# A change to a kernel

A Trainium2 kernel in raw Bass. Each change is traced through the code before it is run; then its result is given, and at the end why.

## The inputs

From the reference program:

~~~python
D_MODEL = 1024
BATCH = 1
SEQ = 1024
DEPTH = 1
MIX_WIDTH = D_MODEL
PLE_DIM = 256
DA_WIDTH = MIX_WIDTH // 2
DA_HEADS = 4
DA_V_DIM = DA_WIDTH // DA_HEADS
DA_HEAD_DIM = DA_V_DIM // 2
ROT_DIM = DA_HEAD_DIM // 4
ROPE_THETA = 500000.0
Q_BLOCK = 128
HG_WIDTH = MIX_WIDTH - DA_WIDTH
HG_HEADS = 4
HG_KEY_DIM = HG_WIDTH // HG_HEADS
HG_VAL_DIM = HG_WIDTH // HG_HEADS
CHUNK = 64
D_FF = 2816
CONV_WIDTH = 3
EPS = 1e-6
IN_SPLIT_SIZES = (
    DA_HEADS * 2 * DA_HEAD_DIM,
    DA_HEADS * 2 * DA_HEAD_DIM,
    DA_HEADS * DA_V_DIM,
    HG_HEADS * HG_KEY_DIM,
    HG_HEADS * HG_KEY_DIM,
    HG_HEADS * HG_KEY_DIM,
    HG_HEADS * HG_VAL_DIM,
    HG_HEADS * HG_VAL_DIM,
)
IN_COLS = sum(IN_SPLIT_SIZES)
IN_SPLIT_POINTS = tuple(int(c) for c in np.cumsum(IN_SPLIT_SIZES)[:-1])
HEAD_DIM = 64
CONV_HEADS = 4
ATTN_HEADS = 8
SGU_HEADS = 4
CONV_W = CONV_HEADS * HEAD_DIM
ATTN_W = ATTN_HEADS * HEAD_DIM
SGU_W = SGU_HEADS * HEAD_DIM
D_MIX = CONV_W + ATTN_W + SGU_W
def setup_inputs(seed=0):
    out = dict(first_inputs(seed))
    for name, value in second_inputs(seed + 1).items():
        if name != "x":
            out[name + "_2"] = value
    return out
def setup_inputs(seed=0):
    import zlib
    import numpy as np
    out = dict(_drawn_inputs(seed))
    spreads = {}
    factors = {'lam_q1': 64.0,
     'hg_lb_gamma': 3.104,
     'ffn_conv_b': 5.149,
     'norm_ple_g': 6.537,
     'q_norm_g_2': 5.144,
     'k_norm_g_2': 7.132,
     'sgu_norm_g_2': 6.376,
     'sgu_b_2': 4.696,
     'norm3_g_2': 36.358}
    for name, (base, spread) in spreads.items():
        noise = np.random.default_rng([zlib.crc32(name.encode()), seed]).standard_normal(out[name].shape)
        drawn = base * np.exp(spread * noise) if base else spread * noise
        out[name] = jnp.asarray(drawn.astype(out[name].dtype))
    for name, factor in factors.items():
        out[name] = (out[name] * factor).astype(out[name].dtype)
    return out
~~~

## The kernel

This version passes the check below. Parts that the changes do not touch are left out, as marked.

~~~python
import itertools
from contextlib import ExitStack
import numpy as np
import concourse.bass as bass
from concourse import mybir
F32 = mybir.dt.float32
F32R = mybir.dt.float32r
I32 = mybir.dt.int32
ALU = mybir.AluOpType
ACT = mybir.ActivationFunctionType
AX_X = mybir.AxisListType.X
P = 128
T = 1024
HALF = 512
# ... lines 15 to 19 left out
HEADS = 4
LEVELS = 7
# ... lines 22 to 42 left out
U_DA = 0
U_HG = U_DA + 3 * HEADS
U_OUT = U_HG + 5 * HEADS
# ... lines 46 to 66 left out
SPREAD = tuple(range(N_DA, N_HG + HEADS - 1))
# ... lines 68 to 91 left out
class Plan:
    def __init__(self, turn, n_pairs, depths, prior, orders):
# ... lines 94 to 108 left out
        self.index = {kind: n for n, kind in enumerate(self.kinds)}
        self.depth_of = {m: jj for ms in self.groups for jj, m in enumerate(ms)}
        self.group_of = {m: g for g, ms in enumerate(self.groups) for m in ms}
        self.slot = [[o for first, o in orders if n >= first][-1][n % 4] for n in range(self.entries)]
        self.before = [max([m for m in range(n) if self.slot[m] == self.slot[n]], default=None)
# ... lines 114 to 120 left out
        for g, ms in enumerate(self.groups):
# ... lines 122 to 152 left out
        for ms in self.groups:
            for jj, m in enumerate(ms):
# ... lines 155 to 160 left out
    def place(self, e):
        return self.slot[e - self.entry0]
# ... lines 163 to 188 left out
def half_no(u, hf):
    return 2 * u + hf + 1
# ... lines 191 to 193 left out
def filling(u0, n, slots, nk=KT, first=0, end=None):
    steps = [(u, hf, k) for u in range(u0, u0 + n) for hf in range(2) for k in range(nk)][first:end]
    return [steps[i * len(steps) // slots:(i + 1) * len(steps) // slots] for i in range(slots)]
def finished(slot, nk=KT):
    return [(u, hf) for u, hf, k in slot if k == nk - 1]
def da_fill(h):
    return (U_DA + 3 * h + 4, 3) if h + 1 < HEADS else (U_HG + 1, 2)
# ... lines 201 to 210 left out
def hg_fill(h):
    return (U_HG + 5 * (h + 1), 3)
def hg_slots(h):
    steps = filling(*hg_fill(h), 1)[0]
    counts = (5, 6, 3, 3, 2, 3, 2, 4, 2, 1, 2, 1, 2, 3, 2, 2, 2, 3)
    slots = [[steps.pop(0) for _ in range(n)] for n in counts]
    return slots
def out_fill():
    steps = filling(U_OUT, KT, 1, HEADS, 0, 51)[0]
    counts = (2, 5, 4, 3, 3, 3, 3, 3, 3, 3, 3, 3, 2, 3, 2, 2, 2, 2)
    return [[steps.pop(0) for _ in range(n)] for n in counts]
def out_bank(j, hf):
    return 6 + hf if j % 2 and j < 6 else hf
def out_tail():
    return [filling(U_OUT, KT, 1, HEADS, a, b)[0] for a, b in ((51, 55), (55, 60), (60, 64))]
# ... lines 226 to 235 left out
def bass_two_blocks(nc, io):
    ctx = ExitStack()
    with ctx:
        def at(name, cols, off, dt=F32, parts=P):
            shape = [parts, *cols] if isinstance(cols, tuple) else [parts, cols]
            return nc.alloc_sbuf_tensor_at(name, shape, dt, offset=SBUF_BASE + off)
        def sem(name):
            return ctx.enter_context(nc.semaphore(name))
        KB = 1024
# ... lines 245 to 268 left out
        rsm = at("rsm", P, SM_END + 256)
        guard = at("guard", P, SM_END + 256 + 512)
        one = cst[:, 0:1]
        invf = cst[:, 4:5]
        lower_rows, upper_rows = cst[:, 72:104], cst[:, 56:88]
        heads = (cst[:, 24:56], cst[:, 8:40])
        S0 = 64 * KB
# ... lines 276 to 281 stand in the diff
        mg_lo = [at(f"mg_lo{k}", T, S0 + o * KB, F32R) for k, o in enumerate((4, 32, 48, 24))]
        dq = [at("dq_even", (2, T), S0), at("dq_odd", (2, T), 144 * KB)]
        dqs = [[at(f"dqs{m}_even", T, (152 + 4 * m) * KB, F32R) for m in range(2)],
               [at(f"dqs{m}_odd", T, TMP + 8256 + 4096 * m, F32R) for m in range(2)]]
        dkk = [[at(f"dkk{m}_even", T, S0 + (53 + 4 * m) * KB, F32R) for m in range(2)],
# ... lines 287 to 308 left out
        hv = at("hv", T, S0 + 12 * KB)
# ... lines 310 to 318 left out
        hmask = at("hmask", (LEVELS, P), TMP + 8256, I32)
# ... lines 320 to 351 left out
        p_raw = [at(f"p_raw{k}", T, S0 + o * KB) for k, o in enumerate((32, 56))]
        e_hi = at("e_hi", (PT, T), S0 + 40 * KB, F32R)
        e_lo_ = [at(f"e_lo_{k}", T, S0 + o * KB, F32R) for k, o in enumerate((32, 56))]
# ... lines 355 to 359 left out
        class Operands:
            def __init__(self, name, places, squares, ring_at, stage_at, raw_at, sum_at):
                self.comb = [[at(f"{name}_comb{n}{j}", (4, HALF), pl[n] * KB, F32R) for n in range(2)]
                             for j, pl in enumerate(places)]
                self.stage = [at(f"{name}_stage{j}", (4, HALF), pl[1] * KB) for j, pl in enumerate(places)]
                self.lower = [[at(f"{name}_lower{n}{j}", T, pl[2 + n] * KB, F32R) for n in range(2)]
                              for j, pl in enumerate(places)]
                self.first = [[at(f"{name}_first{n}{j}", HALF, pl[4 + n] * KB, F32R) for n in range(2)]
                              for j, pl in enumerate(places)]
                self.square = [at(f"{name}_square{t}", T, squares[t] * KB) for t in range(2)]
                self.ring = [[at(f"{name}_ring{n}{r}", (3, HALF), o[n] * KB, F32R) for n in range(2)]
                             for r, o in enumerate(ring_at)]
                self.wait_ = [at(f"{name}_wait{r}", (3, HALF), o * KB) for r, o in enumerate(stage_at)]
                self.raw = [quarter] + [[at(f"{name}_raw{jj}{i}", HALF, o * KB)[:, :] for i, o in enumerate(os)]
                                        for jj, os in enumerate(raw_at)]
                self.sums = [asum, chunk] + [at(f"{name}_sum{jj}", HALF, o * KB) for jj, o in enumerate(sum_at)]
# ... lines 376 to 397 left out
        def last_first(of):
            if of is of1:
# ... lines 400 to 411 left out
        pieces = (slice(0, HALF), slice(HALF, HALF + HALF // 2), slice(HALF + HALF // 2, T))
        def ring(tile, r):
            return tile[:, r // 2, r % 2 * HALF:(r % 2 + 1) * HALF]
        ps = ctx.enter_context(nc.psum_tensor("ps", [P, 8, HALF], F32))
        def banks(a, n=2):
            return ps[:, a:a + n, :].rearrange("p a b -> p (a b)")
        gate_row, conv, upper = banks(5), banks(5), ps[:, 7, :]
# ... lines 419 to 422 left out
        factors = nc.dram_tensor("factors", (len(SPREAD), KT, P), F32, kind="Internal").ap()
# ... lines 424 to 428 left out
        w_split = sem("w_split")
        acc_full = sem("acc_full")
        acc_free = sem("acc_free")
        x_in = [sem(f"x_in{k}") for k in range(KT)]
# ... lines 433 to 445 left out
        fac_in = sem("fac_in")
# ... lines 447 to 450 left out
        dve_step = sem("dve_step")
# ... lines 452 to 487 left out
        decayed = sem("decayed")
# ... lines 489 to 561 left out
        def _(sp_):
            for k in range(KT):
                sp_.dma_start(x[:, k, :], io["x"][:, k, :]).then_inc(x_in[k], 16)
# ... lines 565 to 568 left out
            def load_mix(u):
                sp_.wait_ge(w_split, u - 1)
# ... lines 571 to 573 left out
            for n, order in enumerate((2, 0, 1)):
# ... lines 575 to 582 left out
            sp_.wait_ge(acc_free, half_no(U_DA, 1))
# ... lines 584 to 586 left out
            def swap_rows(h, i):
                t = 1 - i
                sp_.wait_ge(acc_free, half_no(U_DA + 3 * h + i, 1))
# ... lines 590 to 598 left out
            def pad_queries(h):
                sp_.wait_ge(qk_high, 4 * h + 4)
                sp_.wait_ge(scored, 2 * KT * h)
                for m in range(2):
                    r = slice(64 * m, 64 * m + 64)
                    sp_.dma_start(dqz[m][r, :].bitcast(F32), dqs[h % 2][m][r, :].bitcast(F32)).then_inc(z_in, 16)
            def spread_factors(n):
                i = SPREAD.index(n)
                sp_.wait_ge(st_inv, n + 1)
                sp_.dma_start(factors[i], rsm[0:P:16, :]).then_inc(fac_out, 16)
                sp_.wait_ge(fac_out, 16 * (i + 1))
                sp_.wait_ge(mix_ready, i)
                if i >= HEADS:
                    sp_.wait_ge(decayed, 14 * (i - HEADS + 1))
                sp_.dma_start((spread_g if i >= HEADS else spread)[:, :], factors[i].rearrange("(o c) t -> o (c t)", o=1).to_broadcast([P, T])
                              ).then_inc(fac_in, 16)
            sp_.wait_ge(swap_dma, 64)
            for u in range(5, 7):
                load_mix(u)
            for h in range(1, HEADS):
                swap_rows(h, 0)
                load_mix(U_DA + 3 * h + 4)
# ... lines 621 to 627 left out
            def weights(name, u0, n, cols=(T, T), first=0, skip=0):
                src = io[name]
                def load(i, s, u):
                    sp_.wait_ge(w_split, u - 1)
# ... lines 632 to 637 left out
            def load_quarter(ff, name, q, i):
                if q == 0 and i % 2 and ff.turn == 0:
                    sp_.wait_ge(w_split, U_OUT)
                elif q == 0:
                    sp_.wait_ge(w_split, (U_PLE, U_PLE2)[ff.turn] - 1 + i // 2)
# ... lines 643 to 655 left out
            for u in range(U_HG + 4, U_OUT):
                if u > U_HG + 5 and (u - U_HG) % 5 == 1:
                    spread_factors(N_HG + (u - U_HG) // 5 - 2)
                load_mix(u)
            for k in range(2 * KT):
                u = U_OUT + k
                sp_.wait_ge(w_split, u - 1)
# ... lines 663 to 665 left out
                if k == 1:
                    sp_.wait_ge(acc_full, half_no(U_OUT - 1, 1))
                if 1 <= k <= KT:
                    sp_.dma_start(xpart[k - 1][:, :], io["x"][:, KORD[k - 1], :]).then_inc(x_in[k - 1], 16)
# ... lines 670 to 735 left out
            def feed_forward_weights(ff, of, first, second, p_name, emb_name, u0):
# ... lines 737 to 762 left out
                for g, ms in enumerate(ff.groups):
                    for at_ in range(7):
                        load_block(ff, of, 7 * g + at_ + 4)
                        i = {0: 3, 2: 0, 3: 2, 5: 1}.get(at_)
                        if i is not None and g + 1 < len(ff.groups):
# ... lines 768 to 776 left out
            def spread_qk_factors(p):
# ... lines 778 to 781 left out
                for t in range(2):
                    for hh in range(2):
                        src = qk_factors[p - 1, :, 2 * t + hh, :].rearrange("(o r) c -> o r c", o=1)
                        sp_.dma_start(spread_qk[64 * hh:64 * hh + 64, t, :].rearrange("p (r c) -> p r c", r=4),
                                      src.to_broadcast([64, 4, T // 4])).then_inc(qk_fac_in, 16)
            for u in range(U_SB, U_OUT2):
# ... lines 788 to 790 left out
                sp_.wait_ge(w_split, u - 1)
# ... lines 792 to 799 left out
        def _(pool):
# ... lines 801 to 809 left out
            def split(u0, n, cols=(T, T)):
                def one_unit(u, s, turn, high_there, calm=None):
                    if not high_there:
# ... lines 813 to 815 left out
                        pool.wait_ge(acc_full, half_no(u - 2, 1))
                        nc.gpsimd.tensor_tensor(w_hi[:, s, 0:cols[s]], w_raw[:, s, 0:cols[s]],
                                                zero.to_broadcast([P, cols[s]]), ALU.add).then_inc(w_hi_done, 1)
# ... lines 819 to 821 left out
                    nc.gpsimd.tensor_tensor(w_lo[:, s, 0:cols[s]], w_raw[:, s, 0:cols[s]],
                                            w_hi[:, s, 0:cols[s]].bitcast(F32), ALU.subtract).then_inc(w_split, 1)
# ... lines 824 to 830 left out
            def split_ahead(u):
                s = u % 2
                pool.wait_ge(w_in[s], 16 * (u // 2 + 1))
                pool.wait_ge(acc_full, half_no(u - 2, 1))
# ... lines 835 to 837 left out
                nc.gpsimd.tensor_tensor(w_lo[:, s, :], w_raw[:, s, :], w_hi[:, s, :].bitcast(F32),
                                        ALU.subtract).then_inc(w_split, 1)
# ... lines 840 to 846 left out
            def lows_and_sums(ff, u0, cols, q):
                for u in range(u0, u0 + KT):
                    s = u % 2
                    pool.wait_ge(w_hi_done, u + 1)
                    nc.gpsimd.tensor_tensor(w_lo[:, s, 0:cols], w_raw[:, s, 0:cols],
                                            w_hi[:, s, 0:cols].bitcast(F32), ALU.subtract).then_inc(w_split, 1)
# ... lines 853 to 861 left out
            def feed_forward(ff, of, u0):
                tt = nc.gpsimd.tensor_tensor
                def unit_low(u):
                    pool.wait_ge(w_hi_done, u + 1)
                    tt(w_lo[:, u % 2, :], w_raw[:, u % 2, :], w_hi[:, u % 2, :].bitcast(F32),
                       ALU.subtract).then_inc(w_split, 1)
# ... lines 868 to 946 left out
            def first_low(u, hi, lo):
                pool.wait_ge(w_hi_done, u + 1)
                nc.gpsimd.tensor_tensor(lo, w_raw[:, u % 2, :], hi.bitcast(F32), ALU.subtract).then_inc(w_split, 1)
            pool.wait_ge(w_split, 1)
# ... lines 951 to 956 left out
            pool.wait_ge(w_split, U_OUT)
# ... lines 958 to 969 left out
        def _(pe):
            mm = nc.tensor.matmul
            def k_step(u, hf, k, s, hi, lo, nk, bank=None, free=None, at_=None):
                bank = hf if bank is None else bank
                n = k if at_ is None else at_
                if n == 0 and hf == 0:
                    pe.wait_ge(w_split, u + 1)
                if n == 0 and free is not None:
                    pe.wait_ge(acc_free, free)
                elif n == 0 and bank == hf and not (isinstance(u, int) and half_no(u, hf) <= 2):
                    pe.wait_ge(acc_free, half_no(u, hf) - 2)
# ... lines 981 to 985 left out
                if n == nk - 1:
                    last.then_inc(acc_full, 1)
# ... lines 988 to 996 left out
            def fill_out(slot):
                for u, hf, k in slot:
# ... lines 999 to 1004 left out
                    if k == 0:
                        if hf == 0:
                            pe.wait_ge(w_split, u + 1)
                        pe.wait_ge(acc_free, half_no(u, hf) - (4 if 0 < j < 7 else 2))
# ... lines 1009 to 1014 left out
                    if k == HEADS - 1:
                        last.then_inc(acc_full, 1)
            def gated_half(u, hf, k):
                if k == 0 and hf == 0:
                    pe.wait_ge(w_split, u + 1)
                if k == 0:
                    pe.wait_ge(acc_free, half_no(u, hf) - (4 if u > U_OUTH else 2))
# ... lines 1022 to 1027 left out
                if k == HEADS - 1:
                    last.then_inc(acc_full, 1)
# ... lines 1030 to 1169 left out
            def feed_forward(ff, of, u_last, n_stat, ss_count):
                t0 = T_ALL * ff.turn
                for first, end in ((0, 2), (2, 3)):
                    for i in range(4):
# ... lines 1174 to 1176 left out
                        if first == 0:
                            pe.wait_ge(e_lo, ff.entry(0, i) + 1)
                            if i in (0, 2):
                                pe.wait_ge(acc_free, half_no(u_last - 1, i // 2))
# ... lines 1181 to 1189 left out
                if ff.turn == 0:
                    pe.wait_ge(acc_free, half_no(u_last, 1))
# ... lines 1192 to 1197 left out
                for q in range(1, ff.n_pairs):
                    for i in range(7):
                        product(ff, of, q, i)
                        if q == 1 and i == 0 and ff.turn:
                            pe.wait_ge(acc_free, half_no(u_last, 1))
# ... lines 1203 to 1208 left out
            def first_steps(u, k, free=None):
# ... lines 1210 to 1221 left out
                pe.wait_ge(w_split, u + 1)
                for hf in range(2):
                    pair(hf, 2)
            def third_step(hf, k):
# ... lines 1226 to 1230 left out
                if k == KT - 1:
                    last.then_inc(acc_full, 1)
# ... lines 1233 to 1249 left out
            pe.wait_ge(w_split, U_DA + 3)
# ... lines 1251 to 1291 left out
            def values_turned(h):
                pe.wait_ge(acc_free, half_no(U_DA + 3 * h + 2, 1))
# ... lines 1294 to 1300 left out
            for h in range(HEADS):
                slots = da_slots(h)
# ... lines 1303 to 1335 left out
            for h in range(HEADS):
                u = U_HG + 5 * h
                slots = hg_slots(h) if h + 1 < HEADS else out_fill()
# ... lines 1339 to 1347 left out
                pe.wait_ge(acc_free, half_no(u + 3, 1))
# ... lines 1349 to 1392 left out
                if h + 1 == HEADS:
                    pe.wait_ge(acc_free, half_no(U_OUT + 5, 1))
# ... lines 1395 to 1480 left out
            pe.wait_ge(acc_free, half_no(U_SB, 1))
# ... lines 1482 to 1528 left out
            for p in range(HEADS):
                u = U_SB + 3 * p
                more = p + 1 < HEADS
                slots = sb_slots(p)
                for n in range(NSEG + 2):
# ... lines 1534 to 1539 left out
                    if n == 0:
                        if p:
                            norm_fill(p, slots[0])
                        pe.wait_ge(acc_free, half_no(u + 2, 1))
# ... lines 1544 to 1550 left out
                    for hh in range(2):
# ... lines 1552 to 1557 left out
                        if n <= NSEG and more:
                            norm_fill(p, slots[2 * n + hh])
                            if 2 * n + hh == S_SUM:
                                pe.wait_ge(sq_qk, 2 * p + 4)
                                pe.wait_ge(acc_free, half_no(u + 4, 1))
# ... lines 1563 to 1620 left out
        def _(dve):
# ... lines 1622 to 1633 left out
            def leave(u, dst, first=0, bank=0):
                for hf in range(2):
                    dve.wait_ge(acc_full, half_no(u, hf))
                    tt(dst[:, first + hf * HALF:first + (hf + 1) * HALF], ps[:, bank + hf, :],
                       rstd[:, hf * HALF:(hf + 1) * HALF], ALU.mult).then_inc(acc_free, 1)
            def leave_half(u, hf, dst, bank=None):
                dve.wait_ge(acc_full, half_no(u, hf))
                tt(dst[:, hf * HALF:(hf + 1) * HALF], ps[:, hf if bank is None else bank, :], rstd[:, hf * HALF:(hf + 1) * HALF],
                   ALU.mult).then_inc(acc_free, 1)
# ... lines 1643 to 1679 left out
            def angles():
# ... lines 1681 to 1684 left out
                for n, off in enumerate((0.0, 0.25)):
# ... lines 1686 to 1689 left out
                both = a.rearrange("p (o t) -> p o t", o=1).to_broadcast([P, 2, 64])
                for source, part in zip((both, dst, dst), TURN):
                    step(stt(dst, w, -part, source, ALU.mult, ALU.add))
# ... lines 1693 to 1711 left out
            def first_low(k):
                dve.wait_ge(x_in[k], 16)
# ... lines 1714 to 1726 left out
            tt(w_lo[:, 0, :], w_raw[:, 0, :], w_hi[:, 0, :].bitcast(F32), ALU.subtract).then_inc(w_split, 1)
# ... lines 1728 to 1741 left out
            def row_max(h, qt, m):
                g = KT * h + qt
                dve.wait_ge(scored, 2 * g + m + 1)
                step(nc.vector.reduce_max(rows[:, m, 0:1], banks(2 + 2 * m), AX_X))
# ... lines 1746 to 1757 left out
            def turn_first(t):
                dve.wait_ge(acc_free, half_no(U_DA + 1 - t, 1))
# ... lines 1760 to 1767 left out
            def rotate(h, t, part):
                qk, other = dq[h % 2][0:80, t, :], ang[0:80, :]
                if part == 0:
                    dve.wait_ge(swap_dma, 64 * (2 * h + 1 - t))
                    step(tt(other, other, sinm[0:80, :], ALU.mult))
                elif part == 1:
# ... lines 1774 to 1777 left out
            def low(h, t, m):
                dve.wait_ge(qk_high, 4 * h + 2 * (1 - t) + m + 1)
                r, o = slice(64 * m, 64 * m + 64), slice(64 * (1 - m), 64 * (1 - m) + 64)
# ... lines 1781 to 1784 left out
            def da_norm(h):
                dve.wait_ge(fac_in, 16 * (h + 1))
                stt(mix[:, h, :], mix[:, h, :], dcol("subln"), spread[:, :], ALU.mult,
# ... lines 1788 to 1790 left out
            leave_half(U_DA + 2, 0, dv[:, :], 4)
# ... lines 1792 to 1797 left out
            leave_half(U_DA + 2, 1, dv[:, :], 7)
            bounds()
            leave(U_DA + 3, dq[1][:, 1, :])
            for h in range(HEADS):
                u_next = da_fill(h)[0]
                slots = da_slots(h)
# ... lines 1804 to 1807 left out
                for qt in range(KT):
# ... lines 1809 to 1818 left out
                    if qt:
                        evict(sum(slots[3 * qt - 3:3 * qt], []), u_next, next_)
                    if h + 1 < HEADS:
# ... lines 1822 to 1826 left out
                        elif qt == 4:
                            for part in range(3):
                                rotate(h + 1, 0, part)
# ... lines 1830 to 1835 left out
                evict(sum(slots[3 * KT - 3:3 * KT], []), u_next, next_)
# ... lines 1837 to 1839 left out
                evict(sum(slots[3 * KT:], []), u_next, next_)
            def chunks(buf, size):
                return buf.rearrange("p (n t) -> p n t", t=size)
            def hg_norm(h, bank=None):
                if bank is None:
                    dve.wait_ge(fac_in, 16 * (HEADS + h + 1))
                else:
                    dve.wait_ge(st_bc, bc_no(N_HG + h))
                step(stt(mix[:, HEADS + h, :], mix[:, HEADS + h, :], col("hgn"),
                         spread_g[:, :] if bank is None else banks(bank), ALU.mult, ALU.mult))
                dve.wait_ge(silu_done, h + 1)
                tt(mix[:, HEADS + h, :], mix[:, HEADS + h, :], hg[:, :], ALU.mult).then_inc(mix_ready, 1)
            def mix_low(k, lo, hi):
                dve.wait_ge(f_hi, F_MIX + k + 1)
                tt(lo[:, :], mix[:, k, :], hi[:, :].bitcast(F32), ALU.subtract).then_inc(f_lo, 1)
            def add_part(slot):
                for u, hf in finished(slot, HEADS):
                    k, c = u - U_OUT, slice(hf * HALF, (hf + 1) * HALF)
                    dve.wait_ge(acc_full, half_no(u, hf))
                    dve.wait_ge(x_in[k], 32)
                    tt(xpart[k][:, c], ps[:, out_bank(k, hf), :], xpart[k][:, c], ALU.add).then_inc(acc_free, 1)
            def weights_low(u):
                dve.wait_ge(w_hi_done, u + 1)
                tt(w_lo[:, u % 2, :], w_raw[:, u % 2, :], w_hi[:, u % 2, :].bitcast(F32),
                   ALU.subtract).then_inc(w_split, 1)
            for h in range(HEADS):
                u = U_HG + 5 * h
# ... lines 1867 to 1870 left out
                slots = hg_slots(h) if h + 1 < HEADS else out_fill()
                def leaves(slot):
                    if h + 1 < HEADS:
                        evict(slot, u_next, next_)
                    else:
                        add_part(slot)
                def decay_pairs(l):
                    src, first = decays(l)
                    dst, to = decays(l + 1)
                    n = T >> (l + 1)
                    step(tt(strided(dst, to, [n, 2], [1, n]), strided(src, first, [2 * n, 2], [2, n]),
                            strided(src, first + 1, [2 * n, 2], [2, n]), ALU.mult))
                if h == 2:
                    for k in range(2):
                        mix_low(k, ma_lo[k], ma_hi[k])
                elif h == 3:
                    mix_low(2, ma_lo[2], ma_hi[2])
                for d in range(2):
                    j = HEADS * d + h
                    dve.wait_ge(sig_done, 4 * h + 2 * d + 2)
                    step(ts(hf_[:, d, :], hf_[:, d, :], dcol("omlb", j), dcol("lb", j), ALU.mult, ALU.add))
                    step(ts(hk[:, d, :], hk[:, d, :], dcol("omlb", j), None, ALU.mult))
# ... lines 1893 to 1900 stand in the diff
                    da_inverse(HEADS - 1)
                    da_root(HEADS - 1)
# ... lines 1903 to 1908 stand in the diff
                if h == 0:
                    da_norm(HEADS - 1)
# ... lines 1911 to 1922 stand in the diff
                    b = slice(32 * r, 32 * r + 32)
                    on = ident[b, b].bitcast(I32).rearrange("p (o t) -> p o t", o=1).to_broadcast([32, KT, 32])
                    ins = nc.vector.copy_predicated(chunks(hatt[b, :], P)[:, :, b], on,
                                                    ps[b, 6, 0:2 * P].rearrange("p (n t) -> p n t", t=32))
# ... lines 1927 to 1938 left out
                def put(l, g):
                    i = 15 * h + 1 + 2 * l + g
                    dve.wait_ge(att_put, i - 1 if l or g else i)
                    mask = hmask[:, l, :].rearrange("p (o t) -> p o t", o=1).to_broadcast([P, 4, P])
# ... lines 1943 to 1946 left out
                for l in range(LEVELS):
                    if l:
                        decay_pairs(l)
                    for g in range(2):
                        i = 2 * l + g
                        dve.wait_ge(lvl_mm, 15 * h + 2 + i)
# ... lines 1953 to 1970 stand in the diff
                    far, first = decays(LEVELS)
                    order = range(KT) if d == 0 else range(KT - 1, -1, -1)
                    order = list(order)
                    for a, c in zip(order[:-1], order[1:]):
# ... lines 1975 to 1983 left out
                        else:
                            step(ins)
                    if d == 0:
                        leaves(slots[2 * LEVELS + 1] + slots[2 * LEVELS + 2])
# ... lines 1988 to 1993 stand in the diff
            add_part(tail[1])
            hg_norm(HEADS - 1, 4)
            add_part(tail[2])
            mix_low(KT - 1, mg_lo[3], mg_hi[3])
# ... lines 1998 to 2000 left out
            def add_to_x(u, k, old=None, bank=0):
                for hf in range(2):
                    c = slice(hf * HALF, (hf + 1) * HALF)
                    dve.wait_ge(acc_full, half_no(u, hf))
                    tt(x[:, k, c], ps[:, bank + hf, :], x[:, k, c] if old is None else old[:, c],
                       ALU.add).then_inc(acc_free, 1)
            def staged(of, jj, gain, part=0):
# ... lines 2008 to 2011 left out
                if jj == KPAIR - 1:
                    scaled, t1 = last_first(of)
                    t0 = STAGES * (of is of2) + jj
                    if part < 2:
                        step(ts(scaled, a[:, HALF:T], gk, None, ALU.mult))
                        stt(t1, a[:, 0:HALF], gk, scaled, ALU.mult, ALU.subtract).then_inc(t_stage, 1)
                    if part == 1:
# ... lines 2019 to 2068 left out
            def out_projection(u0, turn, of, gain):
                def scaled(k):
                    dve.wait_ge(x_in[k], 16 * turn)
# ... lines 2072 to 2075 left out
                for n in range(KT):
# ... lines 2077 to 2082 left out
                    dve.wait_ge(acc_free, half_no(u0 + n, 1))
# ... lines 2084 to 2122 left out
            def downs(ff, of, h, gain):
# ... lines 2124 to 2127 left out
                def add_up(n):
                    if ff.turn == 0 or n < KT - 2:
                        add_square((Q_PLE, Q_3)[ff.turn], n, banks((5, 2)[ff.turn]), [sq[:, r, 0:T] for r in range(2)],
                                   KT - 3 if ff.turn else KT - 1)
                for g in range(len(ff.groups)):
                    for at_ in range(7):
                        if g + 1 == len(ff.groups) and at_ == 6:
                            for j in range(2):
                                r = slice(2 * j, 2 * j + 2)
# ... lines 2137 to 2139 left out
                            for j in range(2):
                                r = slice(2 * j, 2 * j + 2)
# ... lines 2142 to 2178 left out
            for n in range(KT):
                k = KORD[n]
                dve.wait_ge(acc_free, half_no(U_OUT + n, 1))
                add_to_x(U_OUTH + n, k, xpart[n], 2 * (n % 2))
                dve.wait_ge(acc_free, half_no(U_OUTH + n, 1))
# ... lines 2184 to 2274 left out
            def last_row():
                k, u = KT - 1, U_PLE2 + KT - 1
                def leave_piece(n):
                    c = pieces[n]
                    hf = c.start // HALF
                    dve.wait_ge(acc_full, half_no(u, hf))
                    tt(pad_a[:, 0, c], ps[:, hf, c.start - hf * HALF:c.stop - hf * HALF], rstd[:, c],
                       ALU.mult).then_inc(acc_free, 1)
# ... lines 2283 to 2350 left out
            for t, gain in enumerate((dcol("qn"), col("kn"))):
                stt(sk[0][:, t, :], sk[0][:, t, :], gain, banks(4 - 2 * t), ALU.mult, ALU.mult).then_inc(qk2_ready, 1)
            leave_half(U_SB + 2, 1, sv[:, :])
            dve.wait_ge(x_out, 16 * KT)
            for p in range(HEADS):
                slots = sb_slots(p)
# ... lines 2357 to 2378 left out
            def short_conv(j):
                dve.wait_ge(acc_free, half_no((U_CV1 if j else U_CV) + 2, 1))
# ... lines 2381 to 2404 left out
            tt(gw[:, :, :], gw[:, :, :], gmask[:, :].rearrange("p (o t) -> p o t", o=1)
               .to_broadcast([P, 4, P]), ALU.mult).then_inc(gw_ready, 1)
# ... lines 2407 to 2449 left out
            for q in range(FF2.n_pairs):
                if q in (2, 3):
                    differences(slice(2 * q - 4, 2 * q - 2))
# ... lines 2453 to 2460 left out
        def _(act):
            def av(out, in_, f, **kw):
                return nc.scalar.activation(out, in_, f, **kw)
# ... lines 2464 to 2486 left out
            def keep_rstd(n, bank=5):
                act.wait_ge(st_bc, bc_no(n))
                av(rstd[:, :], banks(bank), ACT.Copy).then_inc(rstd_ready, 1)
# ... lines 2490 to 2501 left out
            def first_high(k):
                act.wait_ge(x_in[k], 16)
# ... lines 2504 to 2518 left out
            def weights_high_first(u, dst):
                act.wait_ge(w_in[u % 2], 16 * (u // 2 + 1))
                if u > 2:
                    act.wait_ge(acc_full, half_no(u - (2 if u == 3 else 4), 1))
# ... lines 2523 to 2540 left out
            act.wait_ge(acc_free, half_no(U_DA + 1, 1))
# ... lines 2542 to 2545 left out
            def exps(h, qt, m):
# ... lines 2547 to 2552 left out
                av(de1[:, :] if m else de0[:, g % 2, :], banks(2 + 2 * m), ACT.Exp, scale=0.125,
# ... lines 2554 to 2565 left out
            def high_q(h, m):
                act.wait_ge(qk_ready, 2 * h + 2)
                r = slice(64 * m, 64 * m + 64)
                av(dqs[h % 2][m][r, :], dq[h % 2][r, 0, :], ACT.Copy).then_inc(qk_high, 1)
            def high_k(h, m):
                act.wait_ge(qk_ready, 2 * h + 1)
                r, o = slice(64 * m, 64 * m + 64), slice(64 * (1 - m), 64 * (1 - m) + 64)
# ... lines 2573 to 2575 left out
            def value_rows(h):
# ... lines 2577 to 2579 left out
                av(dvt[:, :, :], banks(4).rearrange("p (c e) -> p c e", c=KT), ACT.Copy).then_inc(v_ready, 1)
# ... lines 2581 to 2585 left out
            for m in range(2):
                r, o = slice(64 * m, 64 * m + 64), slice(64 * (1 - m), 64 * (1 - m) + 64)
                act.wait_ge(qk_high, m + 1)
                av(dkk[0][m][o, :], dkk[0][m][r, :].bitcast(F32), ACT.Copy)
            for m in range(2):
                r = slice(64 * m, 64 * m + 64)
# ... lines 2592 to 2613 left out
                if h:
                    act.wait_ge(st_sum, N_DA + h)
                av(ang[:, :], mix[:, h, :], ACT.Square).then_inc(o_sq, 1)
            act.dma_start(hmask[:, :, :], io["hmask"]).then_inc(hmask_in, 16)
# ... lines 2618 to 2623 stand in the diff
                av(w_hi[:, u % 2, :], w_raw[:, u % 2, :], ACT.Copy).then_inc(w_hi_done, 1)
            for h in range(HEADS):
                u = U_HG + 5 * h
                hzh = hz[h % 2]
                for d in range(2):
                    act.wait_ge(acc_free, half_no(u + 1 + d, 1))
                    av(hf_[:, d, :], hzh[d][:, :], ACT.Sigmoid).then_inc(sig_done, 1)
                    av(hk[:, d, :], hzh[d][:, :], ACT.Sigmoid, scale=-1.0).then_inc(sig_done, 1)
                if h + 1 == HEADS:
                    mix_high(3, ma_hi[3])
                    mix_high(4, mg_hi[0])
                row_sqrt(N_HG + h - 1)
                act.wait_ge(v_tr, HEADS + h + 1)
                av(hvt[:, :, :], banks(2).rearrange("p (c e) -> p c e", c=KT), ACT.Copy).then_inc(v_ready, 1)
                if h + 1 < HEADS:
                    weights_high(u + 5)
                for l in range(LEVELS):
                    for g in range(2):
                        if l:
                            act.wait_ge(k_decayed, 14 * h + 2 * l + g - 1)
                        else:
                            act.wait_ge(q_first, h + 1)
                        hs = 1 << l
# ... lines 2647 to 2656 stand in the diff
                        act.wait_ge(kv_mm, 2 * h + 1)
                    av(hkd[:, d:KT - 1 + d, :], banks(2).rearrange("p (c e) -> p c e", c=KT)[:, d:KT - 1 + d, :],
                       ACT.Copy).then_inc(kdt_ready, 1)
                if h + 1 < HEADS:
                    weights_high(u + 9)
                if h == 1:
                    mix_high(0, ma_hi[0])
                    mix_high(1, ma_hi[1])
                elif h == 2:
                    mix_high(2, ma_hi[2])
                act.wait_ge(acc_free, half_no(u + 4, 1))
                av(hg[:, :], hg[:, :], ACT.Silu).then_inc(silu_done, 1)
                act.wait_ge(ho_mm, h + 1)
                av(mix[:, HEADS + h, :], banks(6), ACT.Copy).then_inc(ho_out, 1)
# ... lines 2671 to 2677 left out
            def load_x(source):
                for k in range(KT):
                    act.wait_ge(f_lo, F_MIX2 + k + 1)
                    act.dma_start(x[:, k, :], source[:, k, :]).then_inc(x_in[k], 16)
            def square_of(q, n, u):
                act.wait_ge(acc_free, half_no(u, 1))
# ... lines 2684 to 2698 left out
            def output_weights_high(u, cols):
                act.wait_ge(w_split, u)
                act.wait_ge(w_in[u % 2], 16 * (u // 2 + 1))
                act.wait_ge(acc_full, half_no(u - 2, 1))
                av(w_hi[:, u % 2, 0:cols], w_raw[:, u % 2, 0:cols], ACT.Copy).then_inc(w_hi_done, 1)
            def combined_high(of, which, jj):
# ... lines 2705 to 2708 left out
                for n, name in enumerate(("T1", "T2", "T3", "T4")):
# ... lines 2710 to 2720 left out
            def entry_high(ff, of, e):
# ... lines 2722 to 2726 left out
                if before is not None:
# ... lines 2728 to 2735 left out
                else:
                    jj = ff.depth_of[q] if what == "down" else 0
                    part = {E_A11: 0, E_A12: 1, E_A22: 3}.get(i)
                    if part is not None:
                        act.wait_ge(quarter_in[part] if jj == 0 else raw_in[jj - 1][part],
                                    16 * ff.load_no[what, q, part])
                        src = of.raw[jj][part]
# ... lines 2743 to 2880 left out
            for n in range(KT):
                if n + 2 < KT:
                    output_weights_high(U_OUTH + n + 2, HALF)
                elif n == KT - 1:
                    act.wait_ge(acc_full, half_no(U_OUTH + n, 1))
                    entry_high(FF1, of1, 3)
                act.wait_ge(acc_free, half_no(U_OUTH + n, 1))
# ... lines 2888 to 2905 left out
            def embedding(u0, turn, n):
                row_sqrt(n)
                keep_rstd(n, 2 if turn else 5)
                for k in range(KT - 1 if turn else KT):
                    for hf in range(2):
                        c = slice(hf * HALF, (hf + 1) * HALF)
                        act.wait_ge(acc_free, half_no(u0 + k, hf))
# ... lines 2913 to 2965 left out
            def square(p, t):
                act.wait_ge(acc_free, half_no(U_SB + 3 * p + t, 1))
                act.wait_ge(st_sum, N_QK + p)
                av((c_buf, ss)[t][:, :], sk[p % 2][:, t, :], ACT.Square).then_inc(sq_qk, 1)
            for p in range(HEADS):
                if p == 0:
# ... lines 2972 to 2974 left out
                    av(rstd_f[:, :], banks(2), ACT.Copy).then_inc(xf_ready, 1)
# ... lines 2976 to 3005 left out
            for j in range(2):
                act.wait_ge(acc_free, half_no(U_SV + j, 1))
# ... lines 3008 to 3016 left out
            for j in range(2):
                act.wait_ge(acc_free, half_no(U_SU + j, 1))
# ... lines 3019 to 3040 left out
            act.wait_ge(acc_full, half_no(U_OUT2 + KT - 1, 1))
            entry_high(FF2, of2, FF2.entry0 + 2)
            entry_high(FF2, of2, FF2.entry0 + 3)
            act.wait_ge(acc_free, half_no(U_OUT2 + KT - 1, 1))
# ... lines 3045 to 3051 left out
            for n, c in enumerate(pieces):
                act.wait_ge(acc_free, half_no(U_PLE2 + KT - 1, n))
# ... lines 3054 to 3149 left out
~~~

## The check

Each version is built for the chip and then run in the instruction-level simulator with its race detector on. The run must end, and the outputs must be finite and agree with the reference within bounds. A version can fail by a data race, a semaphore race, a deadlock, NaN or inf, wrong values, a read of memory that it has not written, or a refusal by the build. The simulator fills memory that was never written with NaN and refuses most reads of bytes that still belong to an earlier tile.

## Change 1, to the kernel above

~~~diff
--- before.py
+++ after.py
@@ -276,6 +276,7 @@
         spread = at("spread", T, -15 * KB)
         spread_g = at("spread_g", T, (64 + 48) * KB)
         xpart = [at(f"part{k}", T, (16 + 4 * k if k < 4 else 32 + 4 * k) * KB) for k in range(KT)]
+        part_out = [at(f"part_out{k}", T, o * KB) for k, o in enumerate((0, 4, 8, 12, 32))]
         ma_hi = [at(f"ma_hi{k}", T, o * KB, F32R) for k, o in enumerate((-15, -11, -7, 64))]
         ma_lo = [at(f"ma_lo{k}", T, (128 + 4 * k) * KB, F32R) for k in range(HEADS)]
         mg_hi = [at(f"mg_hi{k}", T, S0 + o * KB, F32R) for k, o in enumerate((8, 12, 36, 52))]
@@ -1893,8 +1894,9 @@
                     if h:
                         dve.wait_ge(ho_mm, h)
                     ins = tt(hqd[:, 1 - d, :], hqh[:, :], hf_[:, d, :], ALU.mult)
+                    if d == 0:
+                        leave_half(u + 3, 0, hv[:, :])
                 ins.then_inc(q_first, 1)
-                leave_half(u + 3, 0, hv[:, :])
                 step(tt(hatt[:, :], hk[:, 0, :], hk[:, 1, :], ALU.add))
                 tt(hatt[:, :], hatt[:, :], hqh[:, :], ALU.mult).then_inc(ksum_ready, 1)
                 if h == 0:
@@ -1903,6 +1905,9 @@
                 else:
                     row_inverse(N_HG + h - 1, 1.0 / P)
                 leave_half(u + 3, 1, hv[:, :])
+                decay_pairs(0)
+                if 0 < h < HEADS - 1:
+                    weights_low(u + 5)
                 if h + 1 == HEADS:
                     mix_low(3, ma_lo[3], ma_hi[3])
                     mix_low(4, mg_lo[0], mg_hi[0])
@@ -1911,12 +1916,10 @@
                 else:
                     hg_norm(h - 1)
                     dve.wait_ge(mix_ready, HEADS + h)
-                if h + 1 < HEADS:
-                    if h == 0:
-                        dve.wait_ge(w_split, U_HG + 5)
+                if h == 0:
+                    dve.wait_ge(w_split, U_HG + 5)
                     weights_low(u + 5)
                 leave_half(u + 4, 0, hg[:, :])
-                decay_pairs(0)
                 leave_half(u + 4, 1, hg[:, :])
                 dve.wait_ge(lvl_mm, 15 * h + 1)
                 for r in range(4):
@@ -1953,18 +1956,19 @@
                         if l:
                             dve.wait_ge(decayed, 14 * h + i - 1)
                         decay(l, g)
-                        if i == 2 * LEVELS - 1:
+                        if i == 2 * LEVELS - 1 and h + 1 < HEADS:
                             leaves(slots[i - 2])
                         put(l, g)
-                        if h + 1 == HEADS and i in (4, 8):
-                            mix_low(4 + i // 4, mg_lo[i // 4], mg_hi[i // 4])
-                        if i and i != 2 * LEVELS - 2:
+                        if i and i != 2 * LEVELS - 2 and h + 1 < HEADS:
                             leaves(slots[i - 1])
-                        if h + 1 < HEADS and i in (2, 8):
+                        if h + 1 < HEADS and i in (1, 8):
                             weights_low(u + 6 + i // 6)
-                leaves(slots[2 * LEVELS - 1] + slots[2 * LEVELS])
                 if h + 1 < HEADS:
+                    leaves(slots[2 * LEVELS - 1] + slots[2 * LEVELS])
                     weights_low(u + 8)
+                else:
+                    dve.wait_ge(acc_free, half_no(U_OUT + 4, 1))
+                    leaves(slots[2 * LEVELS])
                 for d in range(2):
                     n = 2 * h + d
                     dve.wait_ge(kv_mm, n + 1)
@@ -1988,6 +1992,11 @@
                 leaves(slots[2 * LEVELS + 3])
                 if h + 1 < HEADS:
                     weights_low(u + 9)
+            for k in (5, 6):
+                mix_low(k, mg_lo[k - 4], mg_hi[k - 4])
+            for k, part in enumerate(part_out):
+                dve.wait_ge(x_in[k], 32)
+                tt(xpart[k][:, :], part[:, :], xpart[k][:, :], ALU.add)
             tail = out_tail()
             add_part(tail[0])
             row_inverse(N_HG + HEADS - 1, 1.0 / P)
@@ -2618,6 +2627,11 @@
             def mix_high(k, hi):
                 act.wait_ge(mix_ready, max(k + 1, HEADS))
                 av(hi[:, :], mix[:, k, :], ACT.Copy).then_inc(f_hi, 1)
+            def parts_leave(slot):
+                for u, hf in finished(slot, HEADS):
+                    k, c = u - U_OUT, slice(hf * HALF, (hf + 1) * HALF)
+                    act.wait_ge(acc_full, half_no(u, hf))
+                    av(part_out[k][:, c], ps[:, out_bank(k, hf), :], ACT.Copy).then_inc(acc_free, 1)
             def weights_high(u):
                 act.wait_ge(w_in[u % 2], 16 * (u // 2 + 1))
                 act.wait_ge(acc_full, half_no(u - 2, 1))
@@ -2647,10 +2661,13 @@
                         av(hkd_flat[:, g * HALF:(g + 1) * HALF].rearrange("p (n h t) -> p n h t", h=2, t=hs),
                            halves(hk, l, g * HALF, HALF), ACT.Copy).then_inc(k_joined, 1)
                         i = 2 * l + g
-                        if h + 1 == HEADS and i in (2, 6):
-                            mix_high(5 + i // 6, mg_hi[1 + i // 6])
+                        if h + 1 == HEADS and i:
+                            parts_leave(out_fill()[i - 1])
                         elif h + 1 < HEADS and i in (1, 7, 13):
                             weights_high(u + 6 + i // 6)
+                if h + 1 == HEADS:
+                    for k in (5, 6):
+                        mix_high(k, mg_hi[k - 4])
                 for d in range(2):
                     act.wait_ge(kd_tr, 2 * h + d + 1)
                     if d:
~~~

### Trace

1. Hunks in order.
- H1: new SBUF tensors `part_out[0..4]`, T fp32 each (4 KiB), at offsets 0, 4, 8, 12, 32 KB.
- H2: `leave_half(u + 3, 0, hv)` moves into the d loop at d == 0, ahead of `ins.then_inc(q_first, 1)`; touches bank 0, `hv`, `acc_full`, `acc_free`.
- H3: `decay_pairs(0)` moves up behind `leave_half(u + 3, 1, hv)`; `weights_low(u + 5)` moves up for h = 1, 2; touches `w_split`, `w_hi_done`.
- H4: the old `weights_low(u + 5)` stays for h = 0 only.
- H5: for h = 3 the DVE drops `leaves(slots[0..12])` and `slots[13]`, and the in-loop `mix_low` 5, 6; `weights_low(u + 6)` moves from i = 2 to i = 1; new wait on `acc_free`.
- H6: `mix_low` 5, 6 after the head loop; five adds `xpart[k] += part_out[k]`.
- H7: ACT `parts_leave` copies a PSUM bank into `part_out` and increments `acc_free`.
- H8: ACT calls `parts_leave(out_fill()[i - 1])` at h = 3; `mix_high` 5, 6 move behind the level loop.

2. Which halves change owner? `out_fill` lists 8 steps a unit (j = u − U_OUT; hf 0, 1; k 0..3). Half (j, hf) finishes at step 8j + 4hf + 3. The running sums of the counts are 2, 7, 11, 14, 17, 20, 23, 26, 29, 32, 35, 38, 40, 43, 45, 47, 49, 51.
- Step 3 (0,0): slot 1. Step 7 (0,1): slot 2. Step 11 (1,0): slot 3. Step 15 (1,1): slot 4. Step 19 (2,0): slot 5. Step 23 (2,1): slot 7.
- Step 27 (3,0): slot 8. Step 31 (3,1): slot 9. Step 35 (4,0): slot 11. Step 39 (4,1): slot 12.
- Slot 13 (steps 40..42) finishes nothing. Step 43 (5,0): slot 14. Step 47 (5,1): slot 16.
ACT runs i = 1..13, so slots 0..12: ten halves, j = 0..4, matching five `part_out` tensors, each written in both halves. Dropping `slots[13]` drops no work. The DVE keeps (5,0) and (5,1).

3. Is `acc_free` counted by two engines unambiguously? With B = 2·U_OUT, `half_no(U_OUT − 1, 1)` = B. The DVE's `leave_half(u + 4, 1, hg)` at h = 3 has u + 4 = U_OUT − 1 and brings the count to B. ACT adds B+1..B+10. The DVE waits for `half_no(U_OUT + 4, 1)` = B + 10 before its increment B+11, which closes that end.
At the front, could ACT's first increment precede the DVE's B-th? ACT waits for `acc_full` ≥ B+1. In `fill_out`, j = 0 waits `acc_free` ≥ `half_no − 2` = B − 1 for hf 0, so this wait alone covers only B−1. ACT's first copy is at i = 2 (l = 1, g = 0), behind `k_decayed` ≥ 14·3 + 1. The DVE issues `decay(l, g)` after `leave_half(u + 4, 1)`; the `k_decayed` increment is in omitted lines. PE also issues slot 1 behind level matmuls that follow `lvl_mm` 46. A later DVE instruction therefore gates ACT, as far as printed.

4. Bank reuse. `out_bank` gives banks 0, 1 for j = 0, 2, 4 and 6, 7 for j = 1, 3, 5. For j = 2, hf 0, PE waits `acc_free` ≥ (B+5) − 4 = B+1, ACT's copy of (0,0). For j = 5, hf 0: B+11−4 = B+7, the copy of (3,0) from bank 6. The increments ride on the ACT instruction itself. Each bank's next writer is held until its copy is complete.

5. Circular wait in the level loop? ACT at i waits for slot i−1 on PE; PE needs `k_joined` from ACT at i, issued just before. If PE issues slot i−1 before needing the join of i+1, no cycle arises. The old DVE code waited for the same slot at the same i, after `put`. PE lines 1349 to 1392 are omitted, so the exact place is not printed.

6. Are the moved splits consumed in time? `mix_high` 5, 6 and `mix_low` 5, 6 fill `mg_hi[1..2]`, `mg_lo[1..2]`. The out fill runs nk = HEADS over U_OUT units, the `ma` operands; `gated_half` belongs to U_OUTH and comes later. `f_hi` order on ACT stays 3, 4, 5, 6, and `f_lo` order on the DVE stays 3, 4, 5, 6, 7. `mix_high(6)` waits `mix_ready` ≥ 7, given by `hg_norm(2)` early at h = 3. Counts unchanged.

7. Read of `part_out` by the DVE. The wait for B+10 precedes all five adds and covers every ACT copy. `x_in[k]` ≥ 32 covers the DMA into `xpart[k]`. Both SBUF inputs start at partition 0; ACT from PSUM to fp32 SBUF is legal. This read is closed.

8. What do the `part_out` bytes overlay? `xpart` lies at 16, 20, 24, 28, 48, 52, 56, 60 KB, leaving 0..16 and 32..48 KB; 0..64 KB is 64 KiB in two 32 KiB parts. SP's loads into `xpart` wait `acc_full` ≥ `half_no(U_OUT − 1, 1)` = B, the end of the last input projection. ACT's copies wait `acc_full` ≥ B+1, which implies it. Owners of 0..16 and 32..36 KB are in omitted lines, 245 to 268 among them; `x[:, KORD[n], :]` is rewritten only later, in `add_to_x`. No printed tensor is overlaid while live.

9. The new adds carry no `then_inc` and no `step`. `tt(xpart[k][:, :], part[:, :], xpart[k][:, :], ALU.add)` writes `xpart[0..4]`. The reader is `add_to_x(U_OUTH + n, k, xpart[n], ...)` on the DVE. Before it stands `dve.wait_ge(acc_free, half_no(U_OUT + n, 1))`, which in the old code was met by the add that wrote `xpart[n]`. Now for n = 0..4 it is met by ACT's copies, at B+2..B+10, and says nothing about the new add. The Trainium skill, "VectorE: DVE Perf Modes", warns that a same-engine read after write needs a semaphore. Does a later wait close it? After the adds come `add_part(tail[0])`, `hg_norm(HEADS − 1, 4)` with a `step(...)` and `dve.wait_ge(silu_done)`, then `mix_low(KT − 1)` incrementing `f_lo`. `add_to_x` waits `acc_full` for U_OUTH, whose matmuls consume the `mg_lo` split that `mix_low(KT - 1)` makes after the adds. The read thus follows a wait on a later DVE instruction's completion, on a queue that the Trainium skill, "PSUM — Partial Sum Buffer", calls strict FIFO. `step` is defined in omitted lines. The order holds through that chain.

10. H2: `ins` keeps its d = 1 value, so `q_first` still rides on the last product. `leave_half(u + 3, 0)` waits `acc_full` for a unit whose PE steps precede `pe.wait_ge(acc_free, half_no(u + 3, 1))`; ACT waits `q_first` only after `v_tr`, which already needs both `hv` halves. No cycle follows.

11. H3: `decay_pairs(0)` reads the level-0 decays, written by `step(ts(hf_...))` earlier; its destination was last used by head h−1, and `dve.wait_ge(ho_mm, h)` precedes. `weights_low(u + 5)` waits `w_hi_done` ≥ u + 6 from ACT's `weights_high(u + 5)`, which follows `row_sqrt`, `v_tr` and `acc_full` for u + 3. `row_inverse` and both `hv` halves are already issued, so none needs `hg_norm(h − 1)`. `weights_low(u + 6)` at i = 1 needs ACT at i = 1, which waits `acc_full` for u + 4 and `q_first`; both are met. `w_split` order stays u+5..u+9.

12. Weighing. No fault follows with certainty from the printed lines. The riskiest new access is the unsignalled add into `xpart[0..4]`, closed by the `step` in `hg_norm(HEADS − 1, 4)` and the `acc_full` wait in `add_to_x`; next is ACT's first `acc_free` increment, closed through `k_decayed`. A remaining risk is a data race on these or on the overlaid bytes. The forecast is a pass.

Verdict before the run: it passes the check (chance of passing: 62 in 100).

### Result

The version failed with a data race.

~~~text
RaceCondition: Single-core race (core 0)
WRITE(spread_g_72) without proper synchronization with prior op WRITE(hdec_142) which is DVE instruction #455, but this WRITE is only synchronized with DVE instructions through #453. The current op is SDMA packets on HWDGE queue of SP (qSPDynamicHW) engines 0,1,2,3,4,5,6,7,8,9,10,11,12,13,14,15 (#86 on engine 0).
Prior Instruction I-19507 : DVE TensorTensor out=[dt.float32@hdec_142_set:[[2032, 128], [1, 1024]]] in=[dt.float32@hf_140_set:[[2048, 128], [2, 1024]], dt.float32@hf_140_set+1:[[2048, 128], [2, 1024]]] op=AluOpType.mult  update:S[dve_step]++1
Current Instruction I-434 :  SP DMACopy wait:S[decayed]>=14 out=[dt.float32@spread_g_72_set:[[1024, 128], [1, 1024]]] in=[dt.float32@factors_set+4096:[[0, 128], [1, 1024]]] queue=qSPDynamicHW mode=Copy oob_is_err=True cce_op=AluOpType.bypass single_packet=False ant_dge_precooked=True  update:S[fac_in]+=16
~~~

## Trying a fix

SP's DMA into `spread_g` waits `decayed` >= 14 and reads `factors` at 4096 = 4 * 1024, so `i` = 4, `n` = `N_HG`. Its prior op, DVE #455, writes `hdec` from `hf_` in steps of 2: `decay_pairs(0)`. The message bounds the ordered DVE work at #453. Count 14 ends head 0's decays, so #455 is head 1's call; the pair reported shows `hdec` overlaying `spread_g`. Hunk 3 put that call ahead of `hg_norm(h - 1)`, whose `fac_in` wait had made the write follow the DMA. The early product could also be overwritten by the factors. Each head from 1 on needs DMA, `hg_norm` read, then `hdec` write. Restoring the call's old place supplies this; a stronger SP wait would still let the factors destroy the product. No other printed move passes an `hdec` write over that read.

~~~diff
--- before.py
+++ after.py
@@ -1906,5 +1906,4 @@
                     row_inverse(N_HG + h - 1, 1.0 / P)
                 leave_half(u + 3, 1, hv[:, :])
-                decay_pairs(0)
                 if 0 < h < HEADS - 1:
                     weights_low(u + 5)
@@ -1921,4 +1920,5 @@
                     weights_low(u + 5)
                 leave_half(u + 4, 0, hg[:, :])
+                decay_pairs(0)
                 leave_half(u + 4, 1, hg[:, :])
                 dve.wait_ge(lvl_mm, 15 * h + 1)
~~~

In heads 1 to 3 the `hdec` write again follows the `fac_in` wait and the stepped read of `spread_g`, as in the passing version. Only `dve_step` order moves; its total and every other count stay. The early splits and ACT's ten evictions remain. A second fault may have been hidden in head 3: the `part_out` bytes, whose owners are partly left out, or the uncounted adds into `xpart`. A pass is more likely than not. Chance of passing: 72 in 100.

The patched version passed the check.

The pass confirms that restoring the old order removes the race, and shows no second fault under this check; the patched version was not run on a chip. The patch cures the fault and gives up hunk 3's early `decay_pairs(0)`, at head 0 too, where no `hg_norm(h - 1)` stands to be passed. In heads 1 to 3 a place straight after `dve.wait_ge(mix_ready, HEADS + h)` would keep the needed order as well; it was not tried.

## Why change 1 failed

The rule comes from the code: bytes that SP's DMA and the DVE both write change hands through waits. SP takes them after `st_inv` and `decayed`. In the kernel before the change the DVE took them back behind `hg_norm(h - 1)`, and the DVE's own order carried that wait to `decay_pairs(0)`.

A chip would be harmed (not run): both contents are live together, so `hg_norm` reads decays or the levels read factors, whichever write lands last.

The trace in hindsight. Step 11 went wrong: "its destination was last used by head h−1, and `dve.wait_ge(ho_mm, h)` precedes." It assumed that the decay buffer has one owner, although `decays` is not printed and the step did not say so. It named `hg_norm(h - 1)` only for `weights_low` and did not list what the move of `decay_pairs(0)` jumped over. No step visited `spread_factors`, where `if i >= HEADS: sp_.wait_ge(decayed, 14 * (i - HEADS + 1))` guards the write to `spread_g`. A factor DMA that waits for the decays to finish points to shared bytes.

The slot counts of step 2 and the `acc_free` values of steps 3 and 4 recount correctly. Step 8's "two 32 KiB parts" has no printed support. Step 5's "the same slot at the same i, after `put`" is false for slot 11: the old DVE code skipped i = 12 and took `slots[11]` at i = 13, before `put`, while ACT now waits for it at i = 12; this did not cause the failure. The unsignalled adds into `xpart`, ranked riskiest in step 12, stand unchanged in the patched version; that pass settles nothing about the chip.

To carry over. When a write is moved earlier in a raw Bass kernel with hand-placed SBUF offsets, list every wait and every access it jumps over, and find which bytes each wait hands back. A wait on a seemingly unrelated semaphore before a DMA, such as `decayed` before `spread_g`, can be a sign of overlaid bytes.
